# A change to a kernel

A Trainium2 kernel in raw Bass. Each change is traced through the code before it is run; then its result is given, and at the end why.

## The inputs

From the reference program:

~~~python
D_MODEL = 1024
BATCH = 1
SEQ = 128
DEPTH = 2
DEC_BATCH = 1
DEC_SEQ = 1024
PAST_LEN = 128
GRID_W = 64
N_MIXERS = 2
N_HYENA = (DEPTH + 1) // 2
N_SSD = DEPTH // 2
RMS_EPS = 1e-6
HY_SHORT_W = 3
HY_EMB = 33
HY_BANDS = (HY_EMB - 1) // 2
HY_HIDDEN = 64
HY_SHORT_DECAY_FRAC = 0.3
HY_LONG_DECAY_FRAC = 1.5
HY_DECAY_TARGET = 1e-2
HY_MAX_DECAY = math.log(HY_DECAY_TARGET) / HY_SHORT_DECAY_FRAC
HY_MIN_DECAY = math.log(HY_DECAY_TARGET) / HY_LONG_DECAY_FRAC
SSD_D_INNER = 2 * D_MODEL
SSD_HEAD_DIM = 64
SSD_HEADS = SSD_D_INNER // SSD_HEAD_DIM
SSD_GROUPS = 4
SSD_STATE = 128
SSD_CONV_W = 5
SSD_CHUNK = 128
SSD_XBC = SSD_D_INNER + 2 * SSD_GROUPS * SSD_STATE
SSD_IN = SSD_D_INNER + SSD_XBC + 2 * SSD_HEADS
N_EXPERTS = 16
EXPERT_FF = 1024
EC_FACTOR = 2
kernel_name = 'hybrid_hyena_ssd_expert_choice_dit_step'
~~~

The reference program's inputs, by name, type and shape:

~~~text
x_prompt: float32 [1, 128, 1024]
x_sample: float32 [1, 1024, 1024]
state_ssd: float32 [1, 1, 2, 32, 64, 128]
c: float32 [1, 1024]
c_ctx: float32 [1024]
norm_g: float32 [2, 2, 1024]
ada_w: float32 [2, 1024, 6144]
ada_b: float32 [2, 6144]
hy_in_w: float32 [1, 1024, 3072]
hy_in_b: float32 [1, 3072]
hy_short_w: float32 [1, 3, 3072]
hy_short_b: float32 [1, 3072]
hy_f_w1: float32 [1, 33, 64]
hy_f_b1: float32 [1, 64]
hy_f_w2: float32 [1, 64, 64]
hy_f_b2: float32 [1, 64]
hy_f_w3: float32 [1, 64, 2048]
hy_f_freq: float32 [1, 64]
hy_f_bias: float32 [1, 1024]
hy_out_w: float32 [1, 1024, 1024]
ssd_in_w: float32 [1, 1024, 5184]
ssd_conv_w: float32 [1, 5, 3072]
ssd_conv_b: float32 [1, 3072]
ssd_dt_bias: float32 [1, 2, 32]
ssd_A_log: float32 [1, 2, 32]
ssd_D: float32 [1, 32]
ssd_norm_g: float32 [1, 2048]
ssd_out_w: float32 [1, 2048, 1024]
moe_router: float32 [2, 1024, 16]
moe_w_gate: float32 [2, 16, 1024, 1024]
moe_w_up: float32 [2, 16, 1024, 1024]
moe_w_down: float32 [2, 16, 1024, 1024]
final_norm_g: float32 [1024]
~~~

## The kernel

This version passes the check below. Parts that the changes do not touch are left out, as marked.

~~~python
from contextlib import ExitStack
import numpy as np
import concourse.bass as bass
from concourse import mybir
F32 = mybir.dt.float32
F32R = mybir.dt.float32r
U32 = mybir.dt.uint32
ALU = mybir.AluOpType
ACT = mybir.ActivationFunctionType
AX = mybir.AxisListType
P = 128
D = 1024
KD = D // P
TILES = 9
# ... lines 15 to 75 left out
COND_PAD = 32
class Modulation:
    def __init__(self, io, keep, ring, rows, s_in, s_acc):
        self.keep, self.ring, self.rows, self.s_in, self.s_acc = keep, ring, rows, s_in, s_acc
        self.ada = io["ada_w"].rearrange("l (u k p) n -> p l u k n", p=P, u=ADA_SLOTS)
    def load_ahead(self, sp, n):
        at, half = n * HALF, ADA_SLOTS // 2
        for v in range(2):
            us = slice(v * half, (v + 1) * half)
            sp.dma_start(self.ahead[:, n - 1, us, :, :], self.ada[:, 0, us, :, at:at + HALF]).then_inc(self.s_ahead[n - 1][v], 16)
    def load(self, sp, n):
        layer, at = n // 12, n % 12 * HALF
        for u in range(ADA_SLOTS):
            if n:
                sp.wait_ge(self.s_acc, (ADA_SLOTS * (n - 1) if n > FRONT_PIECES else 0) + u + 1)
            sp.dma_start(self.ring[:, u, :, :], self.ada[:, layer, u, :, at:at + HALF]).then_inc(self.s_in[u], 16)
    def product(self, pe, n, out):
        ahead = 1 <= n < FRONT_PIECES
        ring = self.ahead[:, n - 1, :, :, :] if ahead else self.ring
        for u in range(ADA_SLOTS):
            if not ahead:
                pe.wait_ge(self.s_in[u], 16 * (n - FRONT_PIECES + 2 if n else 1))
            elif u % 2 == 0:
                pe.wait_ge(self.s_ahead[n - 1][u // 2], 16)
            for k in range(ADA_K):
                for j in range(4):
                    ins = pe.matmul(out[32 * j:32 * j + 32, :], self.keep["cond_t"][:, u * ADA_K + k, :],
                                    ring[:, u, k, j * P:(j + 1) * P],
                                    start=(u == 0 and k == 0), stop=(u == ADA_SLOTS - 1 and k == ADA_K - 1))
            ins.then_inc(self.s_acc, 1)
    def finished(self, eng, n):
        eng.wait_ge(self.s_acc, ADA_SLOTS * (n + 1))
def row_blocks(a):
    return a.rearrange("(n j w) -> j n w", j=4, w=P)
def phase_front(nc, io, keep):
    mod = keep["modulation"]
    rows = mod.rows
    with ExitStack() as ctx:
        m = Mem(nc, ctx, "front_")
        RING = 3
        cond_rows = m.sb("cond_rows", [16, P])
        cond_t = keep["cond_t"]
        stage = m.sb("stage", [P, 4, P])
        filt = keep["filter_net"]
        filt.weights(m)
        HF = 3
        w, split = keep["hy_w"], keep["hy_split"]
        s_wh, s_wl = keep["s_hy_lead"], keep["s_hy_rest"]
        d_all = m.sb("d_all", [P, 1, HEADS])
        s_d = m.sem("d_in")
        work = keep["hyena_work"][:, :].rearrange("p (n d) -> p n d", d=D)
        xr, pos, xn, junk = work[:, 0:RING, :], work[:, 3:5, :], work[:, 5:7, :], work[:, 7, :]
        hf = m.sb("h", [P, HF, KD, P])
        st = m.sb("stats", [P, 2, 3])
        pb = keep["first_banks"]
        s_c = m.sem("cond_in")
        s_stage = m.sem("stage_in")
        s_rows0 = m.sem("rows_zero")
        s_bias = m.sem("bias_in")
        s_pad = m.sem("cond_padding_zero")
        s_ct = m.sem("cond_transposed")
        s_silu = m.sem("cond_ready")
        s_row = m.sem("piece_in_rows")
        s_dve = m.sem("dve")
        s_tr = m.sem("param_transposed")
        s_mt = m.sem("rows_transposed")
        s_done = m.sem("params_kept")
        s_gain = m.sem("gain_ready")
        s_x = [m.sem(f"x_in{b}") for b in range(RING)]
        s_pos = [m.sem(f"pos_in{b}") for b in range(2)]
        s_add = m.sem("x_added")
        s_sq = m.sem("squared")
        s_rt = m.sem("root")
        s_rc = m.sem("reciprocal")
        s_xn = m.sem("scaled")
        s_xt = m.sem("x_transposed")
        s_ea = m.sem("evicted_act")
        s_ed = m.sem("evicted_dve")
        s_hi = m.sem("leading_ready")
        s_lo = m.sem("trailing_ready")
# ... lines 156 to 170 stand in the diff
            return keep["gain1"][:, 0, c, k:k + 1], keep["shift1"][:, 0, c, k:k + 1]
        with nc.Block() as block:
            @block.sync
            def _(sp):
                sp.dma_start(cond_rows[0:8, :], io["c_ctx"].rearrange("(k p) -> k p", p=P)).then_inc(s_c, 16)
                sp.dma_start(cond_rows[8:16, :], io["c"][0].rearrange("(k p) -> k p", p=P)).then_inc(s_c, 16)
                filt.load(sp)
                mod.load(sp, 0)
                for n in range(1, FRONT_PIECES):
                    mod.load_ahead(sp, n)
                for t in range(TILES):
                    b = t % RING
                    if t >= RING:
                        sp.wait_ge(s_xn, t - RING + 1)
                    sp.dma_start(xr[:, b, :], src(t)).then_inc(s_x[b], 16)
                    if t:
                        if t >= 3:
                            sp.wait_ge(s_add, t - 2)
                        sp.dma_start(pos[:, t % 2, :], io["pos"][(t - 1) * P:t * P, :]).then_inc(s_pos[t % 2], 16)
                    if t in WEIGHTS_BEHIND:
                        hyena_weights(sp, io, keep, t - WEIGHTS_BEHIND[0])
                hyena_weights(sp, io, keep, 2)
                mod.load(sp, FRONT_PIECES)
            @block.gpsimd
            def _(pool):
                for n, name in enumerate(("hy_f_b1", "hy_f_b2", "hy_f_freq")):
                    for half in range(2):
                        pool.dma_start(stage[F_ROW + n:F_ROW + n + 1, 3, half * HY_HID:(half + 1) * HY_HID], io[name]
                                       ).then_inc(s_stage, 16)
# ... lines 200 to 205 stand in the diff
                    b = t % 2
                    if t == 0:
                        act.wait_ge(s_x[0], 16)
                    else:
                        act.wait_ge(s_add, t)
                        act.wait_ge(s_sq, t)
                    if t >= 2:
                        act.wait_ge(s_rc, t - 1)
                    act.activation(junk, xr[:, t % RING, :], ACT.Square, accum_out=st[:, b, 0:1]).then_inc(s_sq, 1)
                    act.wait_ge(s_sq, t + 1)
                    act.activation(st[:, b, 1:2], st[:, b, 0:1], ACT.Sqrt, bias=keep["eps"][:, 0:1], scale=1.0 / D
                                   ).then_inc(s_rt, 1)
                def tile_evict(t):
                    act.wait_ge(s_xt, t + 1)
                    if t == 0:
                        act.wait_ge(s_gain, 4)
                    if t >= HF:
# ... lines 223 to 229 stand in the diff
                        act.wait_ge(filt.s_mm, 2)
                    act.wait_ge(s_ea, ACT_K * (t + 1))
                    act.wait_ge(s_ed, (KD - ACT_K) * (t + 1))
                    act.activation(h_hi[:, :, t * P:(t + 1) * P], hf[:, t % HF, :, :], ACT.Copy).then_inc(s_hi, 1)
                act.wait_ge(s_ct, 1)
                act.wait_ge(s_pad, 2)
                for c in range(2):
                    act.activation(cond_t[:, :, c], pb[:, 0, 8 * c:8 * c + 8], ACT.Silu).then_inc(s_silu, 1)
                act.wait_ge(s_rows0, 1)
                for layer in range(2):
                    for c in range(2):
                        act.dma_start(rows[c::32, layer * 12:layer * 12 + 12, :], row_blocks(io["ada_b"][layer])
                                      ).then_inc(s_bias, 16)
                filt.sine(act, 0)
                tile_stats(0)
                for t in range(TILES + 2):
                    if t + 1 < TILES:
                        tile_stats(t + 1)
                    if 1 <= t <= TILES:
                        tile_evict(t - 1)
                    if t >= 2:
                        tile_lead(t - 2)
                    if t in WEIGHTS_BEHIND:
                        q = t - WEIGHTS_BEHIND[0]
                        act.wait_ge(keep["s_hy_w"][q], 16)
                        act.activation(split[:, q, 0, :, :], w[:, q, :, :], ACT.Copy).then_inc(s_wh, 1)
            @block.tensor
            def _(pe):
# ... lines 258 to 263 stand in the diff
                pe.wait_ge(keep["s_const"], 16)
                pe.wait_ge(s_c, 32)
                pe.transpose(pb[:, 0, 0:16], cond_rows[:, :], keep["ident"][0:16, 0:16]).then_inc(s_ct, 1)
                pe.wait_ge(s_silu, 2)
                mod.product(pe, 0, pb[:, PIECE_BANK[0], 0:P])
                pe.wait_ge(s_stage, 16 * (len(keep["param_rows"]) + 6))
                for n, cnt in enumerate(keep["param_counts"]):
                    pe.transpose(pb[:, PARAM_BANK, n * P:n * P + cnt], stage[0:cnt, n, :],
                                 keep["ident"][0:cnt, 0:cnt]).then_inc(s_tr, 1)
                filt.products(pe, pb, 0)
                mod.product(pe, 1, pb[:, PIECE_BANK[1], 0:P])
                for n in range(2, FRONT_PIECES):
                    pe.wait_ge(s_row, n - 1)
                    mod.product(pe, n, pb[:, PIECE_BANK[n], 0:P])
                pe.wait_ge(s_row, FRONT_PIECES)
                for n in range(FRONT_PIECES):
                    ins = pe.transpose(pb[:, MOD_BANK, n * P:(n + 1) * P], rows[:, n, :], keep["ident"][:, :])
                ins.then_inc(s_mt, 1)
                filt.products(pe, pb, 1)
# ... lines 283 to 293 stand in the diff
                        for q, piece, ks in THIRDS_BEHIND[t]:
                            project(q, piece, ks)
            @block.vector
            def _(dve):
                ch = Chain(dve, s_dve)
                dve.memset(cond_t[:, :, :], 0.0).then_inc(s_pad, 1)
                dve.memset(rows[:, :, :], 0.0).then_inc(s_rows0, 1)
                ch.link(dve.memset(keep["eps"][:, :], EPS))
                dve.memset(st[:, :, :], 0.0).then_inc(s_pad, 1)
                def piece(n):
                    mod.finished(dve, n)
                    dve.tensor_tensor(rows[:, n, :], pb[:, PIECE_BANK[n], 0:P], rows[:, n, :], ALU.add).then_inc(s_row, 1)
                def tile_position(t):
                    b = t % RING
                    if 0 < t < TILES:
                        dve.wait_ge(s_x[b], 16 * (t // RING + 1))
                        dve.wait_ge(s_pos[t % 2], 16 * ((t + 1) // 2))
                        dve.tensor_tensor(xr[:, b, :], xr[:, b, :], pos[:, t % 2, :], ALU.add).then_inc(s_add, 1)
                def tile_scale(t):
                    b = t % 2
                    dve.wait_ge(s_rt, t + 1)
                    dve.reciprocal(st[:, b, 2:3], st[:, b, 1:2]).then_inc(s_rc, 1)
                    dve.wait_ge(s_rc, t + 1)
                    if t >= 2:
                        dve.wait_ge(s_xt, t - 1)
                    dve.tensor_scalar(xn[:, b, :], xr[:, t % RING, :], st[:, b, 2:3], None, ALU.mult).then_inc(s_xn, 1)
                def tile_evict(t):
                    dve.wait_ge(s_xt, t + 1)
                    if t >= HF:
# ... lines 323 to 334 stand in the diff
                for n, cnt in enumerate(keep["param_counts"]):
                    dve.tensor_copy(keep["prm"][:, n, 0:cnt], pb[:, PARAM_BANK, n * P:n * P + cnt]).then_inc(s_done, 1)
                dve.wait_ge(s_done, 4)
                filt.angles(dve, pb, 0)
                piece(1)
                piece(2)
                piece(3)
                dve.wait_ge(s_d, 16)
                for h in range(2):
                    dve.tensor_copy(keep["d_skip"][h * HEAD:(h + 1) * HEAD, :], d_all[h * HEAD:(h + 1) * HEAD, 0, h::2])
                tile_position(1)
                dve.wait_ge(s_mt, 1)
                turned = pb[:, MOD_BANK, :].rearrange("p (n j w) -> p n j w", n=FRONT_PIECES, j=4)
                for c in range(2):
                    modulation_columns(dve, keep, 0, c, slice(0, KD), turned[:, 0:2, :, c], turned[:, 2:4, :, c], s_gain)
                dve.wait_ge(s_gain, 4)
                for t in range(TILES + 3):
                    if t:
# ... lines 353 to 360 stand in the diff
                        q = t - 1 - WEIGHTS_BEHIND[0]
                        dve.wait_ge(s_wh, q + 1)
                        dve.tensor_tensor(split[:, q, 1, :, :], w[:, q, :, :], split[:, q, 0, :, :].bitcast(F32),
                                          ALU.subtract).then_inc(s_wl, 1)
                    if t == 0:
                        filt.first_angle(dve, pb, 1)
def modulation_columns(dve, keep, layer, c, ks, shift, scale, s_gain):
    if shift is not None:
        dve.tensor_copy(keep["shift1"][:, layer, c, ks].rearrange("p (n j) -> p n j", j=4), shift).then_inc(s_gain, 1)
    if scale is not None:
        gains = keep["prm"][:, 3, layer * KD + ks.start:layer * KD + ks.stop]
        dve.scalar_tensor_tensor(keep["gain1"][:, layer, c, ks].rearrange("p (n j) -> p n j", j=4), scale, 1.0,
                                 gains.rearrange("p (n j) -> p n j", j=4), ALU.add, ALU.mult).then_inc(s_gain, 1)
def phase_norm(nc, io, keep, layer):
    x_rows = io["x_dram"].rearrange("(t p) d -> t p d", p=P)
    with ExitStack() as ctx:
        m = Mem(nc, ctx, f"norm{layer}_")
        RING = 4
        xr = m.sb("x", [P, RING, D])
        xn = m.sb("xn", [P, 2, D])
        junk = m.sb("junk", [P, D])
        HF = 3
        hf = m.sb("h", [P, HF, KD, P])
        w, split, wdt, dt_split = keep["ssd_w"], keep["ssd_split"], keep["ssd_wdt"], keep["ssd_dt_split"]
        s_wh, s_wl, s_dts = keep["s_ssd_lead"], keep["s_ssd_rest"], keep["s_ssd_dt_split"]
        LOADS_BEHIND, DT_SPLIT_AT, SPLIT_AT = RING + 1, 3, 4
        FIRST, SECOND = range(0, KD // 2), range(KD // 2, KD)
        THIRDS_BEHIND = {5: ((None, 0, FIRST),), 6: ((None, 0, SECOND),), 7: ((0, 0, FIRST),),
                         8: ((0, 0, SECOND), (None, 1, range(KD)), (0, 1, range(KD)))}
        st = m.sb("stats", [P, 2, 3])
        pb = keep["ssd_banks"]
        s_x = [m.sem(f"x_in{b}") for b in range(RING)]
        s_warm = m.sem("root_table_in")
        s_sq = m.sem("squared")
        s_rt = m.sem("root")
        s_rc = m.sem("reciprocal")
        s_xn = m.sem("scaled")
        s_tr = m.sem("transposed")
        s_ea = m.sem("evicted_act")
        s_ed = m.sem("evicted_dve")
        s_hi = m.sem("leading_ready")
        s_lo = m.sem("trailing_ready")
        h_hi, h_lo = keep["h_parts"]
        def turned(t, k):
            return pb[:, ((6, 7), (2, 5))[t % 2][k // 4], (k % 4) * P:(k % 4 + 1) * P]
        def args(t, k):
            c = CTX if t == 0 else LATENT
            return keep["gain1"][:, layer, c, k:k + 1], keep["shift1"][:, layer, c, k:k + 1]
        with nc.Block() as block:
            @block.sync
            def _(sp):
                for t in range(TILES):
                    b = t % RING
                    if t >= RING:
                        sp.wait_ge(s_xn, t - RING + 1)
                    sp.dma_start(xr[:, b, :], x_rows[t]).then_inc(s_x[b], 16)
                    if t == LOADS_BEHIND:
                        ssd_first(sp, io, keep)
            @block.scalar
            def _(act):
                def tile_stats(t):
                    b = t % 2
                    act.wait_ge(s_x[t % RING], 16 * (t // RING + 1))
                    if t:
                        act.wait_ge(s_sq, t)
                    if t >= 2:
                        act.wait_ge(s_rc, t - 1)
                    act.activation(junk[:, :], xr[:, t % RING, :], ACT.Square, accum_out=st[:, b, 0:1]).then_inc(s_sq, 1)
                    act.wait_ge(s_sq, t + 1)
                    act.activation(st[:, b, 1:2], st[:, b, 0:1], ACT.Sqrt, bias=keep["eps"][:, 0:1], scale=1.0 / D
                                   ).then_inc(s_rt, 1)
                def tile_evict(t):
                    act.wait_ge(s_tr, t + 1)
                    if t >= HF:
                        act.wait_ge(s_lo, t - HF + 1)
                    for k in range(0, 4):
                        gain, shift = args(t, k)
                        act.activation(hf[:, t % HF, k, :], turned(t, k),
                                       ACT.Identity, bias=shift, scale=gain).then_inc(s_ea, 1)
                def tile_lead(t):
                    act.wait_ge(s_ea, 4 * t + 4)
                    act.wait_ge(s_ed, 4 * t + 4)
                    act.activation(h_hi[:, :, t * P:(t + 1) * P], hf[:, t % HF, :, :], ACT.Copy).then_inc(s_hi, 1)
# ... lines 444 to 460 left out
            def _(pe):
                def project(q, piece, ks):
# ... lines 463 to 466 left out
                    pe.wait_ge(s_lo, 3 * piece + 3)
# ... lines 468 to 471 left out
                for t in range(TILES):
                    pe.wait_ge(s_xn, t + 1)
                    if t >= 2:
                        pe.wait_ge(s_ea, 4 * (t - 1))
                        pe.wait_ge(s_ed, 4 * (t - 1))
# ... lines 477 to 484 left out
            def _(dve):
# ... lines 486 to 493 left out
                def tile_evict(t):
                    dve.wait_ge(s_tr, t + 1)
                    if t >= HF:
                        dve.wait_ge(s_lo, t - HF + 1)
                    for k in range(4, KD):
                        gain, shift = args(t, k)
                        dve.tensor_scalar(hf[:, t % HF, k, :], turned(t, k),
                                          gain, shift, ALU.mult, ALU.add).then_inc(s_ed, 1)
                def tile_rest(t):
                    dve.wait_ge(s_hi, t + 1)
                    dve.tensor_tensor(h_lo[:, :, t * P:(t + 1) * P], hf[:, t % HF, :, :],
                                      h_hi[:, :, t * P:(t + 1) * P].bitcast(F32), ALU.subtract).then_inc(s_lo, 1)
                for t in range(TILES + 3):
                    if t < TILES:
                        tile_scale(t)
                    if t >= 3:
                        tile_rest(t - 3)
                    if 1 <= t <= TILES:
                        tile_evict(t - 1)
                    if t == DT_SPLIT_AT + 1:
                        dve.wait_ge(s_dts, 1)
                        dve.tensor_tensor(dt_split[:, 1, :, :], wdt[:, :, :], dt_split[:, 0, :, :].bitcast(F32), ALU.subtract
                                          ).then_inc(s_dts, 1)
                    if t == SPLIT_AT + 1:
                        dve.wait_ge(s_wh, 1)
                        dve.tensor_tensor(split[:, 0, 1, :, :], w[:, 0, :, :], split[:, 0, 0, :, :].bitcast(F32),
                                          ALU.subtract).then_inc(s_wl, 1)
# ... lines 521 to 525 left out
def phase_hyena_in(nc, io, keep):
    mod = keep["modulation"]
    rows = mod.rows
    with ExitStack() as ctx:
# ... lines 530 to 532 left out
        filt = keep["filter_net"]
# ... lines 534 to 540 left out
        s_hi, s_lo = keep["s_hy_lead"], keep["s_hy_rest"]
# ... lines 542 to 562 left out
        def bank(q):
# ... lines 564 to 568 left out
        def piece_out(q):
            return pb[:, bank(q), THIRD:HALF]
        def turned_out(q):
            return pb[:, bank(q) + 1, THIRD:HALF]
# ... lines 573 to 575 left out
        with nc.Block() as block:
            @block.sync
            def _(sp):
# ... lines 579 to 589 left out
                for q in range(HY_TILES):
                    if q + 3 < HY_TILES:
                        sp.wait_ge(s_lo, q + 1)
# ... lines 593 to 607 left out
            def _(pe):
                def project(q):
                    pe.wait_ge(s_lo, q + 1)
# ... lines 611 to 613 left out
                    product3(pe, lambda piece: pb[:, bank(q) + piece, 0:THIRD],
# ... lines 615 to 642 left out
            def _(act):
                def evict(q):
# ... lines 645 to 654 left out
                    act.activation(pad[:, pd, 1:1 + CTX_ROWS], pb[:, bank(q), 0:CTX_ROWS], ACT.Identity, bias=bias)
                    act.activation(pad[:, pd, LAT_AT + 1:THIRD + 3], pb[:, bank(q), CTX_ROWS:THIRD], ACT.Identity, bias=bias)
                    act.activation(pad[:, pd, THIRD + 3:GAPPED + 1].rearrange("p (a c) -> p a c", c=THIRD),
                                   pb[:, bank(q) + 1:bank(q) + 3, 0:THIRD], ACT.Identity, bias=bias).then_inc(s_ev, 1)
# ... lines 659 to 662 left out
                def lead(q):
                    act.wait_ge(keep["s_hy_w"][q % 3], 16 * (q // 3 + 1))
                    if q >= 2:
                        act.wait_ge(s_lo, q - 1)
                        act.wait_ge(s_mm, q - 1)
                    act.activation(split[:, q % 2, 0, :, :], w[:, q % 3, :, :], ACT.Copy).then_inc(s_hi, 1)
# ... lines 669 to 679 left out
                for q in range(HY_TILES):
# ... lines 681 to 683 left out
                    if q == 1:
                        filt.sine(act, 1)
# ... lines 686 to 691 left out
            def _(dve):
                def rest(q):
                    dve.wait_ge(s_hi, q + 1)
                    dve.tensor_tensor(split[:, q % 2, 1, :, :], w[:, q % 3, :, :],
                                      split[:, q % 2, 0, :, :].bitcast(F32), ALU.subtract).then_inc(s_lo, 1)
# ... lines 697 to 719 left out
                filt.other_angles(dve, 1)
# ... lines 721 to 761 left out
class Filter:
    PIECES = 3
    WIDTH = FOLD // PIECES
    def __init__(self, nc, m, io, filt, prm, columns, later, mod):
        self.io, self.filt, self.col = io, filt, columns
# ... lines 767 to 771 left out
        self.arg, self.turns = (arg, filt), (turns, later)
# ... lines 773 to 776 left out
        self.s_first = m.sem("angle_summed")
# ... lines 778 to 803 left out
    def sine(self, act, layer):
        act.wait_ge(self.s_arg, layer + 1)
        act.activation((self.h1, self.filt)[layer][:, :], self.arg[layer][:, :], ACT.Sin).then_inc(self.s_sin, 1)
# ... lines 807 to 809 left out
    def first_angle(self, dve, pb, layer):
# ... lines 811 to 818 left out
        dve.tensor_scalar(arg[:, :].rearrange("p (a c) -> p a c", c=self.WIDTH), pb[:, 0:self.PIECES, 0:self.WIDTH],
                          self.freq, col[:, layer:1 + layer], ALU.mult, ALU.add).then_inc(self.s_first, 1)
    def other_angles(self, dve, layer):
        ch = Chain(dve, self.s_dve, 2 + 4 * layer)
        arg, turns = self.arg[layer], self.turns[layer]
        dve.wait_ge(self.s_first, layer + 1)
        ch.link(dve.tensor_scalar(turns[:, :], arg[:, :], 1 / (2 * np.pi), ROUND, ALU.mult, ALU.add))
        ch.link(dve.tensor_scalar(turns[:, :], turns[:, :], ROUND, None, ALU.subtract))
# ... lines 827 to 862 left out
def phase_long_conv(nc, io, keep):
    with ExitStack() as ctx:
# ... lines 865 to 910 left out
        filt = keep["filt"]
# ... lines 912 to 918 left out
        with nc.Block() as block:
# ... lines 920 to 950 left out
            def _(pe):
# ... lines 952 to 988 left out
                with pe.Fori(0, 2) as h:
                    pe.wait_ge(s_half, h * 64 + 64)
                    pe.wait_ge(s_ve, h * CT_HALF)
                    for i, pair in enumerate(PAIRS):
# ... lines 993 to 997 left out
                        for back in range(2):
                            rows = slice(back * HY_HID, (back + 1) * HY_HID)
                            ins = pe.matmul(pb[:, 4 + 2 * (i % 2) + back, :], filt[rows, pair * P:(pair + 1) * P], w3[rows, :],
# ... lines 1001 to 1090 left out
            def _(dve):
                tt_ = dve.tensor_tensor
                with dve.Fori(0, 2) as h:
# ... lines 1094 to 1104 left out
                    def rest(out, src, lead, ready):
                        dve.wait_ge(s_zh, h * 18 + ready)
                        tt_(out, src, lead.bitcast(F32), ALU.subtract).then_inc(s_zl, 1)
# ... lines 1108 to 1131 left out
                    tt_(zz(1), a, b, ALU.subtract).then_inc(s_zk, 1)
                    rest_filter(0)
                    rest_filter(1)
                    tt_(zz(2), zz(4), zz(6), ALU.subtract).then_inc(s_zk, 1)
                    tt_(zz(3), zz(7), zz(5), ALU.subtract).then_inc(s_zk, 1)
                    rest_filter(2)
                    for n in range(4):
                        step(tt_(q(n), q(n), q(n + 4), ALU.subtract))
# ... lines 1140 to 1143 left out
                    step(tt_(q(5), q(3), q(1), ALU.subtract))
# ... lines 1145 to 1147 left out
                    stt(zz(5), q(4), -SQ, q(2), ALU.mult, ALU.subtract).then_inc(s_zk, 1)
# ... lines 1149 to 1165 left out
                    tt_(zz(2), x(0), x(2), ALU.subtract).then_inc(s_zu, 1)
                    tt_(x(3), x(3), x(1), ALU.subtract).then_inc(s_zu, 1)
                    tt_(zz(0), a, b, ALU.add).then_inc(s_zu, 1)
                    tt_(zz(1), a, b, ALU.subtract).then_inc(s_zu, 1)
# ... lines 1170 to 1174 left out
                    stt(zz(5), b, -SQ, x(2), ALU.mult, ALU.subtract).then_inc(s_zu, 1)
# ... lines 1176 to 1183 left out
                    for at, blk in enumerate(U_ORDER):
# ... lines 1185 to 1193 left out
                        step(tt_(yf[blk][:, RE, :], halves[0], halves[1], ALU.subtract))
# ... lines 1195 to 1204 left out
                    for ct in range(CT_HALF):
# ... lines 1206 to 1212 left out
                        step(tt_(t_(2, 2), piece(2, 2), piece(4, 2), ALU.subtract))
                        step(tt_(t_(4), piece(6), piece(7), ALU.add))
                        step(tt_(t_(5), piece(6), piece(7), ALU.subtract))
                        done()
                        step(tt_(t_(6), t_(4), piece(0), ALU.add))
                        step(tt_(t_(7), t_(4), piece(0), ALU.subtract))
# ... lines 1219 to 1222 left out
                        step(tt_(y[2], t_(7), t_(3), ALU.subtract))
                        done()
                        step(tt_(t_(6), t_(2), t_(1), ALU.subtract))
                        step(tt_(t_(7), t_(2), t_(1), ALU.add))
                        step(tt_(t_(0), t_(5), piece(1), ALU.subtract))
# ... lines 1228 to 1245 left out
class Router:
# ... lines 1247 to 1382 left out
    def shift(self, dve, ch, n):
# ... lines 1384 to 1386 left out
        dve.tensor_tensor(self.lg[:, a:b, :], self.lg[:, a:b, :], self.top[:, 0, a:b].unsqueeze(2).broadcast_to([P, b - a, EXPERTS]),
                          ALU.subtract).then_inc(self.s_sh, 1)
# ... lines 1389 to 1399 left out
def phase_hyena_out(nc, io, keep):
    x_rows = io["x_dram"].rearrange("(t p) d -> t p d", p=P)
    with ExitStack() as ctx:
# ... lines 1403 to 1419 left out
        s_hi = m.sem("leading_ready")
        s_lo = m.sem("trailing_ready")
# ... lines 1422 to 1434 left out
        with nc.Block() as block:
            @block.sync
            def _(sp):
                def load_g(t):
                    if t >= G_RING:
                        sp.wait_ge(s_lo, lead_count(t - G_RING))
# ... lines 1441 to 1467 left out
            def _(act):
                def lead(t):
                    act.wait_ge(s_g[t % G_RING], 16 * (t // G_RING + 1))
                    if t >= 2:
                        act.wait_ge(s_mm, t - 1)
                        act.wait_ge(s_lo, lead_count(t - 2))
                    act.activation(g_parts[:, t % 2, 0, :, :], g[:, t % G_RING, :, :], ACT.Copy).then_inc(s_hi, 1)
                for half in range(2):
                    act.wait_ge(s_w[half], 16)
                    for piece in range(W_PIECES):
                        ks, cols = weight_piece(half, piece)
                        act.activation(w_parts[:, 0, ks, cols], w[:, ks, cols], ACT.Copy).then_inc(s_hi, 1)
# ... lines 1480 to 1505 left out
            def _(pe):
                def project(t, half):
                    if half == 0:
                        pe.wait_ge(s_lo, lead_count(t))
                        if t >= 2:
                            pe.wait_ge(s_t, t - 1)
                    for k in range(KD):
                        if t == 0 and half and k % 2 == 0:
                            pe.wait_ge(s_lo, piece_count(1, k // 2))
# ... lines 1515 to 1536 left out
            def _(dve):
                ch = Chain(dve, router.s_dve)
                def rest_of_weights(half):
                    for piece in range(W_PIECES):
                        ks, cols = weight_piece(half, piece)
                        dve.wait_ge(s_hi, piece_count(half, piece))
                        dve.tensor_tensor(w_parts[:, 1, ks, cols], w[:, ks, cols], w_parts[:, 0, ks, cols].bitcast(F32), ALU.subtract
                                          ).then_inc(s_lo, 1)
                def rest(t):
                    dve.wait_ge(s_hi, lead_count(t))
                    dve.tensor_tensor(g_parts[:, t % 2, 1, :, :], g[:, t % G_RING, :, :],
                                      g_parts[:, t % 2, 0, :, :].bitcast(F32), ALU.subtract).then_inc(s_lo, 1)
# ... lines 1549 to 1594 left out
class Choice:
# ... lines 1596 to 1616 left out
    def choose(self, dve, ch):
# ... lines 1618 to 1633 left out
        ch.link(dve.tensor_tensor(idxf[first, :], idxf[first, :], late[:, 1, :], ALU.subtract))
# ... lines 1635 to 1674 left out
def phase_route(nc, io, keep, layer):
    x_rows = io["x_dram"].rearrange("(t p) d -> t p d", p=P)
    h_rows = io["h_dram"].rearrange("(t p) d -> t p d", p=P)
    with ExitStack() as ctx:
# ... lines 1679 to 1720 left out
        with nc.Block() as block:
# ... lines 1722 to 1836 left out
            def _(dve):
# ... lines 1838 to 1857 left out
                def shift(n):
# ... lines 1859 to 1861 left out
                    dve.tensor_tensor(lg[:, a:b, :], lg[:, a:b, :], top[:, 0, a:b].unsqueeze(2).broadcast_to([P, b - a, EXPERTS]),
                                      ALU.subtract).then_inc(s_sh, 1)
# ... lines 1864 to 1895 left out
def phase_experts(nc, io, keep, layer):
    with ExitStack() as ctx:
# ... lines 1898 to 1958 left out
        with nc.Block() as block:
# ... lines 1960 to 2147 left out
            def _(dve):
                def rest(e, half, part):
                    dve.wait_ge(s_wh, e * 4 + (2 * half + part + 1))
                    ks = slice(4 * part, 4 * part + 4)
                    dve.tensor_tensor(wd[:, half, 1, ks, :], ring[:, 4 + half, ks, :], wd[:, half, 0, ks, :].bitcast(F32),
                                      ALU.subtract).then_inc(s_wl, 1)
# ... lines 2154 to 2197 left out
                def expert(e, last):
                    for f in range(KD):
# ... lines 2200 to 2206 left out
                        dve.tensor_tensor(hid_parts[:, 1, f, :], hid[:, f % 2, :], hid_parts[:, 0, f, :].bitcast(F32),
                                          ALU.subtract).then_inc(s_hl, 1)
# ... lines 2209 to 2294 left out
def phase_ssd_in(nc, io, keep):
    with ExitStack() as ctx:
# ... lines 2297 to 2311 left out
        s_hi, s_lo, s_dts = keep["s_ssd_lead"], keep["s_ssd_rest"], keep["s_ssd_dt_split"]
# ... lines 2313 to 2342 left out
        def bank(q):
# ... lines 2344 to 2372 left out
        with nc.Block() as block:
            @block.sync
            def _(sp):
# ... lines 2376 to 2401 left out
                def load(q):
                    if q < TILES_IN:
                        sp.wait_ge(s_lo, q - SSD_RING + 1)
# ... lines 2405 to 2430 left out
            def _(pe):
                def project(q, half):
                    if half == 0:
                        pe.wait_ge(s_lo, q + 1)
                        if q >= 2:
                            pe.wait_ge(s_ev, q - 1)
                    ins = product3(pe, lambda piece: pb[:, bank(q) + piece, 0:THIRD],
# ... lines 2438 to 2553 left out
            def _(act):
                ch = Chain(act, s_act)
                def lead(q):
# ... lines 2557 to 2559 left out
                    if q >= 2:
                        act.wait_ge(s_lo, q - 1)
                        act.wait_ge(s_mm, q - 1)
                    act.activation(split[:, q % 2, 0, :, :], w[:, q % SSD_RING, :, :], ACT.Copy).then_inc(s_hi, 1)
                def z_tile(q):
                    act.wait_ge(s_mm, q + 1)
                    wait_out_free(act, q)
                    act.activation(out[:, q % 2, 0:TOK].rearrange("p (a c) -> p a c", c=THIRD),
                                   pb[:, bank(q):bank(q) + 3, 0:THIRD], ACT.Silu).then_inc(s_ev, 1)
                def xbc_tile(q):
# ... lines 2570 to 2574 left out
                    act.activation(pad[:, b, 2:2 + CTX_ROWS], pb[:, bank(q), 0:CTX_ROWS], ACT.Copy)
                    act.activation(pad[:, b, LAT_AT + 2:THIRD + 4], pb[:, bank(q), CTX_ROWS:THIRD], ACT.Copy)
                    act.activation(pad[:, b, THIRD + 4:GAPPED + 2].rearrange("p (a c) -> p a c", c=THIRD),
                                   pb[:, bank(q) + 1:bank(q) + 3, 0:THIRD], ACT.Copy).then_inc(s_ev, 1)
# ... lines 2579 to 2688 left out
            def _(dve):
                ch = Chain(dve, s_dve)
                def rest(q):
                    if q >= TILES_IN:
                        return
                    dve.wait_ge(s_hi, q + 1)
                    dve.tensor_tensor(split[:, q % 2, 1, :, :], w[:, q % SSD_RING, :, :], split[:, q % 2, 0, :, :].bitcast(F32),
                                      ALU.subtract).then_inc(s_lo, 1)
# ... lines 2697 to 2829 left out
def phase_scan(nc, io, keep):
# ... lines 2831 to 2833 left out
    with ExitStack() as ctx:
# ... lines 2835 to 2892 left out
        with nc.Block() as block:
# ... lines 2894 to 3027 left out
            def _(dve):
                def exponents(n):
# ... lines 3030 to 3033 left out
                    for h in range(GH):
                        col = HEADS + g * GH + h
                        ins = dve.tensor_scalar(cum[:, r, BWD, h, :], cum[:, r, BWD, h, :], rates[:, t, R_CUM, col:col + 1], 0.0,
                                                ALU.subtract, ALU.min)
# ... lines 3038 to 3117 left out
def build(nc, io):
    with ExitStack() as ctx:
# ... lines 3120 to 3156 left out
        keep["filt"] = early.sb("filt", [P, FOLD])
# ... lines 3158 to 3163 left out
        with ExitStack() as inner:
# ... lines 3165 to 3175 left out
            keep["filter_net"] = Filter(nc, early, io, keep["filt"], keep["prm"], columns, later, keep["modulation"])
            keep["h_parts"] = [inner.enter_context(nc.sbuf_tensor(f"h0_{part}", [P, KD, TOK], F32R))
# ... lines 3178 to 3185 left out
        with ExitStack() as ssd:
            keep["rates"] = ssd.enter_context(nc.sbuf_tensor("rates", [P, TILES, 5, 2 * HEADS], F32))
            with ExitStack() as inner:
                keep["h_parts"] = [inner.enter_context(nc.sbuf_tensor(f"h1_{part}", [P, KD, TOK], F32R))
# ... lines 3190 to 3281 left out
~~~

## The check

Each version is built for the chip and then run in the instruction-level simulator with its race detector on. The run must end, and the outputs must be finite and agree with the reference within bounds. A version can fail by a data race, a semaphore race, a deadlock, NaN or inf, wrong values, a read of memory that it has not written, or a refusal by the build. The simulator fills memory that was never written with NaN and refuses most reads of bytes that still belong to an earlier tile.

## Change 1, to the kernel above

~~~diff
--- before.py
+++ after.py
@@ -156,15 +156,15 @@
         h_hi, h_lo = keep["h_parts"]
         PIECE_BANK = (3, 4, 3, 4)
         WEIGHTS_BEHIND = (2, 3)
-        ACT_K = 5
+        ACT_K = 4
         FIRST, SECOND = range(0, KD // 2), range(KD // 2, KD)
         THIRDS_BEHIND = {5: ((0, 0, FIRST),), 6: ((0, 0, SECOND),), 7: ((1, 0, FIRST),),
                          8: ((1, 0, SECOND), (0, 1, range(KD)), (1, 1, range(KD)))}
         PARAM_BANK, MOD_BANK = 7, 4
         def src(t):
             return io["x_prompt"][0] if t == 0 else io["x_sample"][0, (t - 1) * P:t * P, :]
-        def turned_x(k):
-            bank = 6 if k < 4 else 5 if k < ACT_K else 7
+        def turned_x(t, k):
+            bank = ((6, 7), (2, MOD_BANK))[t % 2][k // ACT_K]
             return pb[:, bank, (k % 4) * P:(k % 4 + 1) * P]
         def args(t, k):
             c = CTX if t == 0 else LATENT
@@ -200,6 +200,10 @@
                 for n, (source, at, cnt) in enumerate(keep["param_rows"]):
                     pool.dma_start(stage[at[1]:at[1] + cnt, at[0], :], source).then_inc(s_stage, 16)
                 pool.dma_start(d_all[:, :], io["ssd_D"].partition_broadcast(P)).then_inc(s_d, 16)
+                for t in range(TILES):
+                    pool.wait_ge(s_hi, t + 1)
+                    pool.tensor_tensor(h_lo[:, :, t * P:(t + 1) * P], hf[:, t % HF, :, :],
+                                       h_hi[:, :, t * P:(t + 1) * P].bitcast(F32), ALU.subtract).then_inc(s_lo, 1)
             @block.scalar
             def _(act):
                 def tile_stats(t):
@@ -223,7 +227,7 @@
                         act.wait_ge(s_lo, t - HF + 1)
                     for k in range(0, ACT_K):
                         gain, shift = args(t, k)
-                        act.activation(hf[:, t % HF, k, :], turned_x(k),
+                        act.activation(hf[:, t % HF, k, :], turned_x(t, k),
                                        ACT.Identity, bias=shift, scale=gain).then_inc(s_ea, 1)
                 def tile_lead(t):
                     if t == 0:
@@ -258,6 +262,8 @@
                 def project(q, piece, ks):
                     pe.wait_ge(s_wl, q + 1)
                     pe.wait_ge(s_lo, 3 * piece + 3)
+                    if 3 * q + piece == MOD_BANK:
+                        pe.wait_ge(s_ed, (KD - ACT_K) * (TILES - 1))
                     product3(pe, lambda piece: pb[:, 3 * q + piece, 0:THIRD],
                              (split[:, q, 0, :, :], split[:, q, 1, :, :]), lambda w_, k: w_[:, k, :],
                              keep["h_parts"], third, ks, (piece,))
@@ -283,11 +289,13 @@
                 pe.wait_ge(s_done, 4)
                 for t in range(TILES):
                     pe.wait_ge(s_xn, t + 1)
-                    if t:
-                        pe.wait_ge(s_ea, ACT_K * t)
-                        pe.wait_ge(s_ed, (KD - ACT_K) * t)
+                    if t == 1:
+                        pe.wait_ge(filt.s_first, 2)
+                    if t >= 2:
+                        pe.wait_ge(s_ea, ACT_K * (t - 1))
+                        pe.wait_ge(s_ed, (KD - ACT_K) * (t - 1))
                     for k in range(KD):
-                        ins = pe.transpose(turned_x(k),
+                        ins = pe.transpose(turned_x(t, k),
                                            xn[:, t % 2, k * P:(k + 1) * P], keep["ident"][:, :])
                     ins.then_inc(s_xt, 1)
                     if t in THIRDS_BEHIND:
@@ -323,12 +331,8 @@
                         dve.wait_ge(s_lo, t - HF + 1)
                     for k in range(ACT_K, KD):
                         gain, shift = args(t, k)
-                        dve.tensor_scalar(hf[:, t % HF, k, :], turned_x(k),
+                        dve.tensor_scalar(hf[:, t % HF, k, :], turned_x(t, k),
                                           gain, shift, ALU.mult, ALU.add).then_inc(s_ed, 1)
-                def tile_rest(t):
-                    dve.wait_ge(s_hi, t + 1)
-                    dve.tensor_tensor(h_lo[:, :, t * P:(t + 1) * P], hf[:, t % HF, :, :],
-                                      h_hi[:, :, t * P:(t + 1) * P].bitcast(F32), ALU.subtract).then_inc(s_lo, 1)
                 dve.wait_ge(s_bias, 64)
                 piece(0)
                 dve.wait_ge(s_tr, 4)
@@ -353,8 +357,6 @@
                         tile_position(t + 1)
                     if t < TILES:
                         tile_scale(t)
-                    if t >= 3:
-                        tile_rest(t - 3)
                     if 1 <= t <= TILES:
                         tile_evict(t - 1)
                     if t - 1 in WEIGHTS_BEHIND:
~~~

### Trace

1. The hunks in order.
   - `ACT_K` goes from 5 to 4. `turned_x(t, k)` uses banks 6, 7 on even tiles and 2, 4 on odd tiles.
   - The Pool queue gains nine `tensor_tensor` subtractions: they wait on `s_hi`, read `hf` and `h_hi`, write `h_lo` and increment `s_lo`.
   - The ACT eviction passes `t`.
   - `project` gains a wait on `s_ed` when the bank equals `MOD_BANK`.
   - The PE tile loop gets `filt.s_first >= 2` at t=1, and its eviction waits now lag by two tiles.
   - The DVE eviction passes `t`. `tile_rest` and its calls are removed from DVE.

2. Bank split. With `ACT_K = 4`, `k // ACT_K` is 0 for k=0..3 and 1 for k=4..7. Offset `(k % 4) * P` ends at 512 fp32, one full 2 KiB bank. ACT reads bank 6 or 2 and DVE reads bank 7 or 4, never the same one. The Trainium skill's PSUM page calls any two engines on one bank and quadrant at once a collision, and the two evictions both wait on `s_xt` with nothing to order them against each other; the split is by bank, which keeps them apart. `MOD_BANK` is assigned before `turned_x` runs.

3. Does the lagged wait let PE overwrite an unread bank? Tile 2 writes 6, 7 after `s_ea >= 4` and `s_ed >= 4`, which is tile 0 evicted. Tile 3 writes 2, 4 after 8 and 8, which is tile 1. Tile 8 waits for 28 and 28, which is tile 6. ACT and DVE each make four increments per tile, in tile order. The two-tile lag matches the two-set rotation.

4. First use of each bank.
   - Tile 0, bank 7: it held parameters. PE waits `pe.wait_ge(s_done, 4)` first, after the DVE copies out of `PARAM_BANK`.
   - Tile 0, bank 6: no earlier printed reader appears.
   - Tile 1, bank 4: it held pieces 1 and 3 and then the turned rows. The last readers are the `modulation_columns` calls. DVE passes `dve.wait_ge(s_gain, 4)` before its tile loop, and `s_xn = 2` comes from inside that loop, so `pe.wait_ge(s_xn, t + 1)` at t=1 covers it.
   - Tile 1, bank 2: `first_angle(dve, pb, 1)` reads `pb[:, 0:self.PIECES, ...]`, banks 0 to 2. Is 2 the right count? `first_angle` increments `s_first` once, and `other_angles` waits `layer + 1`, which for layer 1 is 2. The new wait therefore holds until that read is complete.

5. Can the `s_first` wait hang? DVE issues `first_angle` at the end of its t=0 trip. Before it stand `tile_scale(0)` and nothing needing tile 1 from PE. PE issues `filt.products(pe, pb, 1)` before its tile loop, so its input needs no later PE work. The wait is satisfied.

6. Projections against the new banks. `3 * q + piece` gives: t=5, 6 bank 0; t=7 bank 3; t=8 bank 3, then 1, then 4. Bank 2 (q=0, piece 2) and bank 5 do not occur in `THIRDS_BEHIND`. Bank 4 at t=8 has last held tile 7's second half. The added wait is `(KD - ACT_K) * (TILES - 1)` = 32 on `s_ed`, exactly tiles 0 to 7 evicted by DVE. Tile 8 uses banks 6 and 7, so no later transpose touches bank 4. The closing value is right.

7. Could that wait of 32 be circular? DVE makes the 32nd increment in `tile_evict(7)`, on its t=8 trip. It needs `s_xt >= 8`, raised after tile 7's transposes and already issued, and `s_lo >= 5`. `tile_scale(8)` ahead of it needs `s_rt >= 9`, from ACT's t=7 trip, and `s_xt >= 7`. None waits for PE's t=8 projections. No cycle.

8. Pool operands. All three of `h_lo`, `hf` and `h_hi` are SBUF, so the ban on Pool touching PSUM is not met. Shapes are [128, 8, 128] on each side. The output is F32R as on DVE, and the input view is bitcast to F32. The GPSIMD page treats `tensor_tensor` as an ordinary elementwise operation there; subtraction into F32R specifically is not stated by the Trainium skill.

9. Who orders Pool's reads? `tile_lead(t)` waits for `s_ea >= 4*(t+1)` and `s_ed >= 4*(t+1)`, then increments `s_hi` on writing `h_hi`. Pool's `wait_ge(s_hi, t + 1)` thus covers ACT's half, DVE's half and the leading part. Across Pool instructions each tile writes a disjoint column range and reads nothing Pool wrote, so the GPSIMD page's warning that cores run ahead of one another finds no cross-core dependence here.

10. Reuse of `hf`. Tile 3 writes slot 0 again. ACT waits `s_lo >= 1`, as does DVE (`t - HF + 1`). That increment is now Pool's completion for tile 0, the last reader of slot 0, and ACT's copy precedes it through `s_hi`. Tile 8 waits for 6, tile 5's slot 2. Every reader is covered, and only Pool increments `s_lo`.

11. Deadlock over the moved subtraction. Tile 0: DVE and ACT evict it in their t=1 trips; ACT leads it at t=2, and Pool then raises `s_lo` to 1. The first wait on it is in the t=4 trips. PE's first `project`, at t=5, needs `s_lo >= 3`, from `tile_lead(2)` on ACT's t=4 trip. Ahead of that lead stand `tile_stats(5)`, needing `s_add >= 5` and `s_rc >= 4`, and `tile_evict(3)`, needing tile 3's transposes. All come earlier than PE's block. At t=8, `s_lo >= 6` needs `tile_lead(5)` in ACT's t=7 trip, behind `tile_evict(6)`; PE has already issued tile 6.

12. Waits removed with `tile_rest`. DVE loses its `s_hi` waits. The remaining DVE work in the loop has its own, for example `tile_scale` by `s_rt` and `s_xt`, eviction by `s_xt` and `s_lo`, weight remainders by `s_wh`. The empty last trips do nothing.

13. Pool's neighbours: its DMAs precede the loop and write `stage` and `d_all`, which the subtraction does not read. `s_lo` values 7 to 9 have no printed waiter within the phase, so `h_lo` tiles 6 to 8 reach the next phase through the end of the `nc.Block()`. The DVE form had no waiter for those counts either; whether the block's end drains Pool is not shown, and that stays a residual risk.

14. Weighing. The riskiest new access is the bank 4 projection against DVE's eviction of tile 7, closed by the wait for 32. Bank 2 against `first_angle` is closed by `s_first >= 2`. No fault emerged from the printed lines; the remaining doubts are Pool's F32R output and the block end. The forecast is a pass.

Verdict before the run: it passes the check (chance of passing: 87 in 100).

### Result

The version passed the check. It also gave the right result on a Trainium2 chip.

## Why change 1 passed

A near version failed with a data race:

~~~text
PsumBankConflict: PSUM bank conflict (core 0): Activation READ(hyin_early_banks) and the earlier DVE READ(hyin_early_banks) both use PSUM bank 4, partitions 0-31, and nothing orders them: the earlier instruction is DVE instruction #42 and engine Activation is only synchronized with DVE instructions through #37.
[cut]
~~~

From that version to this one:

~~~diff
--- before.py
+++ after.py
@@ -157,5 +157,5 @@
         PIECE_BANK = (3, 4, 3, 4)
         WEIGHTS_BEHIND = (2, 3)
-        ACT_K = 5
+        ACT_K = 4
         FIRST, SECOND = range(0, KD // 2), range(KD // 2, KD)
         THIRDS_BEHIND = {5: ((0, 0, FIRST),), 6: ((0, 0, SECOND),), 7: ((1, 0, FIRST),),
@@ -165,5 +165,5 @@
             return io["x_prompt"][0] if t == 0 else io["x_sample"][0, (t - 1) * P:t * P, :]
         def turned_x(t, k):
-            bank = (6 if k < 4 else 5 if k < ACT_K else 7) if t % 2 == 0 else (2 if k < 4 else MOD_BANK)
+            bank = ((6, 7), (2, MOD_BANK))[t % 2][k // ACT_K]
             return pb[:, bank, (k % 4) * P:(k % 4 + 1) * P]
         def args(t, k):
@@ -201,4 +201,8 @@
                     pool.dma_start(stage[at[1]:at[1] + cnt, at[0], :], source).then_inc(s_stage, 16)
                 pool.dma_start(d_all[:, :], io["ssd_D"].partition_broadcast(P)).then_inc(s_d, 16)
+                for t in range(TILES):
+                    pool.wait_ge(s_hi, t + 1)
+                    pool.tensor_tensor(h_lo[:, :, t * P:(t + 1) * P], hf[:, t % HF, :, :],
+                                       h_hi[:, :, t * P:(t + 1) * P].bitcast(F32), ALU.subtract).then_inc(s_lo, 1)
             @block.scalar
             def _(act):
@@ -260,5 +264,4 @@
                     pe.wait_ge(s_lo, 3 * piece + 3)
                     if 3 * q + piece == MOD_BANK:
-                        pe.wait_ge(s_ea, ACT_K * (TILES - 1))
                         pe.wait_ge(s_ed, (KD - ACT_K) * (TILES - 1))
                     product3(pe, lambda piece: pb[:, 3 * q + piece, 0:THIRD],
@@ -331,8 +334,4 @@
                         dve.tensor_scalar(hf[:, t % HF, k, :], turned_x(t, k),
                                           gain, shift, ALU.mult, ALU.add).then_inc(s_ed, 1)
-                def tile_rest(t):
-                    dve.wait_ge(s_hi, t + 1)
-                    dve.tensor_tensor(h_lo[:, :, t * P:(t + 1) * P], hf[:, t % HF, :, :],
-                                      h_hi[:, :, t * P:(t + 1) * P].bitcast(F32), ALU.subtract).then_inc(s_lo, 1)
                 dve.wait_ge(s_bias, 64)
                 piece(0)
@@ -359,6 +358,4 @@
                     if t < TILES:
                         tile_scale(t)
-                    if t >= 3:
-                        tile_rest(t - 3)
                     if 1 <= t <= TILES:
                         tile_evict(t - 1)
~~~

The split of each transposed tile between ACT and DVE could most easily have broken. With `ACT_K = 4`, `((6, 7), (2, MOD_BANK))[t % 2][k // ACT_K]` gives ACT banks 6 or 2 and DVE banks 7 or 4, so no bank is shared by the two evictions.

In the near version `ACT_K` was 5, and on odd tiles every `k >= 4` used `MOD_BANK`. ACT's fifth activation (k=4) and DVE's k=5, 6, 7 then read bank 4 of the same tile, both released by `s_xt` and ordered by nothing else. The message names two reads, ACT and DVE, on bank 4, partitions 0-31; the earlier DVE read is one of those evictions, since the `piece` and `modulation_columns` reads of bank 4 precede the `s_xn` increments behind `s_xt`. Its even tiles kept banks 6 and 5 for ACT and 7 for DVE.

The deciding rule is in the message and in the PSUM page: two engines on one bank and quadrant at once collide, even reading disjoint columns. The page reports hardware errors and wrong data for such overlap; no chip run of the near version is shown.

Reuse holds through the two-tile lag, 4*(t-1) on each counter, and `(KD - ACT_K) * (TILES - 1)` = 32 before the bank 4 projection.

The trace in hindsight. Step 2 decided it: it derived the one-engine-per-bank split from `k // ACT_K` and the PSUM page, which is exactly what the near version lacked. The recounts agree: 28 before tile 8, 32 before bank 4, `s_lo` 5 for evicting tile 7 and 6 for tile 8. Steps 4 and 5 rest partly on left-out lines: the layer 0 increment of `s_first` is not printed, so 2 was inferred from the wait in `other_angles`. The pass settles for the simulator that this wait is met, that the build accepts Pool's F32R subtraction (step 8) and that the block end covers the last `h_lo` tiles (step 13); the chip run gave right results too.

To carry over. When two engines evict one transposed tile, map every column block to its bank and check that the split index falls on a bank boundary: unordered reads of one bank and quadrant by ACT and DVE are a conflict even at disjoint columns.
